# A change to a kernel

A Trainium2 kernel in raw Bass. Each change is traced through the code before it is run; then its result is given, and at the end why.

## The inputs

From the reference program:

~~~python
D_MODEL = 1024
BATCH = 1
SEQ = 512
DEPTH = 2
D_MIX = D_MODEL
N_DIRS = 2
DN_HEADS = 4
DN_DK = 128
DN_DV = 128
DN_KEY = DN_HEADS * DN_DK
DN_VAL = DN_HEADS * DN_DV
DN_CONV = 5
DN_CHUNK = 64
HY_WIDTH = D_MIX - DN_VAL
HY_ORDER = 2
HY_SHORT = 3
HY_EMB = 33
HY_FILTER_HIDDEN = 64
HY_DIRS = 2
HY_FAST_DECAY_PCT = 0.3
HY_SLOW_DECAY_PCT = 1.5
HY_DECAY_TARGET = 1e-2
D_FF = 2816
RMS_EPS = 1e-6
_O_Q = DN_KEY
_O_K = 2 * DN_KEY
_O_V = _O_K + DN_VAL
_O_Z = _O_V + DN_VAL
_O_B = _O_Z + N_DIRS * DN_HEADS
_O_A = _O_B + N_DIRS * DN_HEADS
D_IN = _O_A + 3 * HY_WIDTH
IN_SPLITS = (_O_Q, _O_K, _O_V, _O_Z, _O_B, _O_A)
N_MIXERS = 2
N_ATTN_LAYERS = (DEPTH + 1) // 2
N_POOL_LAYERS = DEPTH // 2
GRID_W = 64
EPS = 1e-6
HEAD_DIM = 64
N_HEADS = D_MODEL // HEAD_DIM
N_KV_HEADS = 4
GQA_GROUP = N_HEADS // N_KV_HEADS
Q_BLOCK = 128
ROPE_THETA = 10000.0
ROPE_PAIRS = HEAD_DIM // 4
QKV_DIM = (N_HEADS + 2 * N_KV_HEADS) * HEAD_DIM
POOL_WINDOWS = (2, 4, 8, 16)
MEM_LEN = 256
def setup_inputs(seed=0):
    out = dict(first_inputs(seed))
    for name, value in second_inputs(seed + 1).items():
        if name != "x":
            out[name + "_2"] = value
    return out
def setup_inputs(seed=0):
    import zlib
    import numpy as np
    out = dict(_drawn_inputs(seed))
    spreads = {}
    factors = {'ffn1_norm': 2.858,
     'dn_norm': 4.247,
     'hy_f_freq': 7.313,
     'hy_norm': 2.939,
     'ffn2_norm': 4.752,
     'attn_norm_2': 5.619,
     'attn_q_gain_2': 8.0,
     'attn_k_gain_2': 8.0,
     'xattn_norm_2': 7.494,
     'mem_norm_2': 5.213,
     'ffn_conv_b_2': 8.218,
     'pool_norm_2': 2.741,
     'pool_scale_2': 2.694,
     'ffn_norm_2': 3.156}
    for name, (base, spread) in spreads.items():
        noise = np.random.default_rng([zlib.crc32(name.encode()), seed]).standard_normal(out[name].shape)
        drawn = base * np.exp(spread * noise) if base else spread * noise
        out[name] = __import__('jax').numpy.asarray(drawn.astype(out[name].dtype))
    for name, factor in factors.items():
        out[name] = (out[name] * factor).astype(out[name].dtype)
    return out
~~~

## The kernel

This version passes the check below. Parts that the changes do not touch are left out, as marked.

~~~python
import math
from contextlib import ExitStack, contextmanager
import numpy as np
import concourse.bass as bass
from concourse import mybir
F32 = mybir.dt.float32
F32R = mybir.dt.float32r
ACT = mybir.ActivationFunctionType
ALU = mybir.AluOpType
AXIS = mybir.AxisListType
P = 128
T = 512
D = 1024
DEPTH = 2
KD = D // P
TT = T // P
# ... lines 17 to 21 left out
HY = 512
HYT = HY // P
ORDERS = 2
HY_CONV = 3
EMB = 33
HID = 64
# ... lines 28 to 32 left out
POOL_WINDOWS = (2, 4, 8, 16)
# ... lines 34 to 59 left out
    def sem(self, what):
        if what not in self.made:
            self.made[what] = self.sems.enter_context(self.nc.semaphore(f"{self.name}_{what}"))
        return self.made[what]
# ... lines 64 to 88 left out
    def sem(self, what):
        return self.stage.sem(self.prefix + what)
class Steps:
    def __init__(self, eng, sem):
        self.eng, self.sem, self.count, self.base = eng, sem, 0, 0
    def then_wait(self, ins):
        ins.then_inc(self.sem, 1)
        self.count += 1
        self.eng.wait_ge(self.sem, self.base + self.count)
    @contextmanager
    def loop(self, i, turns, per_turn):
        before, self.base, self.count = self.base + self.count, self.base + self.count + i * per_turn, 0
# ... lines 101 to 116 left out
class Early:
    def __init__(self, nc, ctx, m, name, src, first, slots=(0, 1), kind=None, ahead=AHEAD):
        self.nc, self.m, self.src, self.first, self.slots, self.kind = nc, m, src, first, slots, kind
# ... lines 120 to 123 left out
    def load(self, sp, S, turns=None):
# ... lines 125 to 132 left out
    def split_act(self, act, S, used=None, slot=0):
# ... lines 134 to 138 left out
    def split_dve(self, dve, S, slot=0):
# ... lines 140 to 143 left out
    def second_act(self, act, S, used=None):
        if self.kind in ("pairs", "rows"):
            self.split_act(act, S, used, 1)
    def second_dve(self, dve, S):
        if self.kind in ("pairs", "rows"):
            self.split_dve(dve, S, 1)
    def products(self, pe, S, mean=None):
# ... lines 151 to 164 left out
        elif self.kind == "rows":
# ... lines 166 to 181 left out
    def out_products(self, pe, S, slot, j, tiles=range(KD // 2, KD), start=True):
# ... lines 183 to 188 left out
class Ring:
# ... lines 190 to 195 left out
    def loads(self, sp, S, src, first, turns, base, width=UNIT):
# ... lines 197 to 201 left out
    def begin_act(self, act, nc, S):
        act.sem_inc(S.sem("w_hi0"), 1)
        if self.early.kind is not None:
            act.sem_inc(S.sem("w_hi1"), 1)
# ... lines 206 to 208 left out
    def begin_dve(self, dve, nc, S):
        dve.sem_inc(S.sem("w_split0"), 1)
        if self.early.kind is not None:
            dve.sem_inc(S.sem("w_split1"), 1)
        else:
            self.split_dve(dve, nc, S, 1, 0)
    def split_act(self, act, nc, S, slot, turn, width=UNIT):
# ... lines 216 to 218 left out
    def split_dve(self, dve, nc, S, slot, turn, width=UNIT):
# ... lines 220 to 225 left out
def square_dve(nc, m, steps, d, done=None):
    steps.then_wait(nc.vector.tensor_tensor(m.sq[:, :], m.x[:, d, :], m.x[:, d, :], ALU.mult))
    last = nc.vector.tensor_tensor(m.ssq[:, :], m.ssq[:, :], m.sq[:, :], ALU.add)
# ... lines 229 to 240 left out
def refine_rsqrt(nc, steps, y, root, square, tmp, eps=EPS):
    steps.then_wait(nc.vector.reciprocal(y, root))
    steps.then_wait(nc.vector.tensor_tensor(tmp, y, y, ALU.mult))
    steps.then_wait(nc.vector.scalar_tensor_tensor(tmp, square, eps, tmp, op0=ALU.add, op1=ALU.mult))
# ... lines 245 to 253 left out
def residual_dve(dve, nc, m, S, steps, d, psum, scale, gain, free=None):
# ... lines 255 to 257 left out
    if free is not None:
        dve.sem_inc(free, 1)
# ... lines 260 to 265 left out
def pair_pe(pe, nc, m, S, ring, i, base, x_tiles, first=None, free="pair_free", after=None, bank=0, slots=(0, 1)):
# ... lines 267 to 280 left out
def free_banks(dve, S, free="pair_free"):
    for slot in range(2):
        dve.sem_inc(S.sem(f"{free}{slot}"), 1)
# ... lines 284 to 339 left out
def gated_ffn(nc, m, early, name, w_pair, pair_first, w_down, down_first, scale, own_gain, gain, then, inner=None):
# ... lines 341 to 348 left out
    with Stage(nc, name) as S:
# ... lines 350 to 533 left out
        def _(dve):
# ... lines 535 to 537 left out
            for b in range(2):
                dve.sem_inc(S.sem(f"down_free{b}"), 1)
# ... lines 540 to 544 left out
            def gated_plain(slot, i):
# ... lines 546 to 550 left out
                dve.sem_inc(S.sem(f"banks_free{slot}"), 1)
# ... lines 552 to 669 left out
def conv_ffn(nc, m, early, name, w_pair, pair_first, w_down, down_first, scale, gain, then, conv_column):
# ... lines 671 to 673 left out
    with Stage(nc, name) as S:
# ... lines 675 to 749 left out
        def _(dve):
# ... lines 751 to 754 left out
            for b in range(2):
                dve.sem_inc(S.sem(f"down_free{b}"), 1)
            inverse_dve(dve, nc, m, S, steps)
            def turn(i, next_width):
                for slot in range(2):
# ... lines 760 to 769 left out
                    dve.sem_inc(S.sem(f"banks_free{slot}"), 1)
# ... lines 771 to 822 left out
        last = nc.tensor.matmul(m.bank[7][:, at + t:at + t + 1], ssq[:, t * P:(t + 1) * P], m.inv_d[:, 0:1],
                                start=True, stop=True)
# ... lines 825 to 830 left out
def rows_pe(pe, nc, m, S, ring, turn, banks, x_tile, tiles, waits=None, ahead=0):
    for slot in range(2):
        pe.wait_ge(S.sem(f"w_split{slot}"), turn + 1)
        for t, k4 in [(t, k4) for k4 in range(4) for t in range(tiles)] if slot == 0 else \
# ... lines 835 to 846 left out
            if k4 == 3:
                last.then_inc(S.sem(f"rows{slot}"), 1)
def attention(nc, m, io, early, gain, out_early, then):
# ... lines 850 to 864 left out
    with ExitStack() as ctx:
        o_region(nc, ctx, m, "a")
        with Stage(nc, "attn") as S:
# ... lines 868 to 883 left out
            ident = S.sb("ident", [P, P], F32R)
# ... lines 885 to 921 left out
            def _(pe):
                def rows(c, t, slot, first=0):
# ... lines 924 to 929 left out
                    last.then_inc(S.sem(f"rows{slot}"), 1)
# ... lines 931 to 933 left out
                for t in range(TT):
                    rows(0, t, 0, AHEAD_ROWS)
                weights_of(0, 1)
                for t in range(TT):
                    rows(0, t, 1)
                pe.wait_ge(S.sem("inverted"), 1)
                weights_of(1, 0)
                for t in range(TT):
                    rows(1, t, 0)
                weights_of(1, 1)
                for t in range(TT):
                    rows(1, t, 1)
                    if t == 1:
                        pe.wait_ge(S.sem("row_lo"), TT)
                        pe.wait_ge(S.sem("v_out"), TT)
                        for kv in range(A_KV):
                            for tt in range(TT):
                                src = k_rot[:, tt, kv, 0:2, :].rearrange("p two d -> p (two d)")
                                last = nc.tensor.matmul(m.bank[kv][:, tt * P:(tt + 1) * P], src, ident[:, :],
                                                        start=True, stop=True)
                            last.then_inc(S.sem("k_turned"), 1)
                for kv in range(A_KV):
                    pe.wait_ge(S.sem("k_moved"), kv + 1)
                    for tt in range(TT):
                        src = k_rot[:, tt, kv, 2:4, :].rearrange("p two d -> p (two d)")
                        last = nc.tensor.matmul(m.bank[kv][:, tt * P:(tt + 1) * P], src, ident[:, :],
# ... lines 960 to 962 left out
                for t in range(2):
                    pe.wait_ge(S.sem("k_moved"), A_KV + t + 1)
                    rows(2, t, 0)
                weights_of(2, 1)
                for t in range(2):
                    rows(2, t, 1)
                pe.wait_ge(S.sem("raw_out"), 1)
                rows(2, 2, 0)
                rows(2, 2, 1)
                def turn(h):
# ... lines 973 to 976 left out
                    for t in range(TT):
                        src = rot[:, h % 2, h // 2, t, :, :].rearrange("p two d -> p (two d)")
                        last = nc.tensor.matmul(m.bank[2][:, t * P:(t + 1) * P], src, ident[:, :], start=True, stop=True)
                    last.then_inc(S.sem("turned"), 1)
# ... lines 981 to 989 left out
                def turn_c(h):
# ... lines 991 to 993 left out
                    nc.tensor.transpose(m.bank[3][0:TT, 0:P], c_col[:, TT * h:TT * h + TT], m.ident[:, :])\
# ... lines 995 to 1017 left out
                for i in range(LAST):
                    if i + 1 < A_HEADS:
                        turn(i + 1)
                    for half in range(2):
# ... lines 1022 to 1028 left out
                        if i == 0:
                            if half == 0:
                                pe.wait_ge(S.sem("raw_out"), 2)
                            rows(2, 3, half)
# ... lines 1033 to 1037 left out
            def _(act):
# ... lines 1039 to 1078 left out
                nc.scalar.activation(ident[:, :], m.ident[:, :], ACT.Copy)
# ... lines 1080 to 1116 left out
                for i in range(LAST):
                    for half in range(2):
# ... lines 1119 to 1125 left out
                        if half == 0:
# ... lines 1127 to 1143 left out
                            if i in (A_HEADS, A_HEADS + 1):
                                slot = i - A_HEADS
                                out_early.split_act(act, S, (S.sem(f"rows{slot}"), 3 * TT), slot)
# ... lines 1147 to 1172 left out
            def _(dve):
# ... lines 1174 to 1256 left out
                def move_queries(h):
                    dve.wait_ge(S.sem("turned"), h + 1)
# ... lines 1259 to 1311 left out
def cross_attention(nc, m, io, i, early, gain, out_early, then):
# ... lines 1313 to 1315 left out
    with ExitStack() as ctx:
# ... lines 1317 to 1324 left out
        with Stage(nc, f"xproj{i}") as S:
# ... lines 1326 to 1352 left out
            def turned_bank(st):
                return m.bank[6 + st]
# ... lines 1355 to 1357 left out
            def _(pe):
# ... lines 1359 to 1399 left out
                def turn_weights(h):
# ... lines 1401 to 1405 left out
                    for st in range(MT):
                        for t in range(TT):
                            last = nc.tensor.transpose(turned_bank(st)[:, t * P:(t + 1) * P],
                                                       prob[:, h % 2, t, st * P:(st + 1) * P], m.ident[:, :])
                        last.then_inc(S.sem("turned"), 1)
# ... lines 1411 to 1451 left out
            def _(act):
# ... lines 1453 to 1457 left out
                def exponentials(h, halves=(0, 1)):
                    for half in halves:
                        act.wait_ge(S.sem("max_done"), 2 * h + half + 1)
                        if h >= 2:
                            act.wait_ge(S.sem("turned"), 2 * (h - 1))
# ... lines 1463 to 1466 left out
                def turned_out(h):
                    for st in range(MT):
                        act.wait_ge(S.sem("turned"), 2 * h + st + 1)
                        if h >= 2:
                            act.wait_ge(S.sem("o_done"), 2 * (h - 1))
                        nc.scalar.activation(prob_t[:, h % 2, st, :], turned_bank(st)[:, :], ACT.Copy)\
# ... lines 1473 to 1497 left out
                for c in range(2):
                    for slot in range(2):
                        act.wait_ge(S.sem(f"rows{slot}"), MT * (c + 1))
# ... lines 1501 to 1525 left out
            def _(dve):
# ... lines 1527 to 1546 left out
                nc.vector.tensor_tensor(m.diag[:, :, :], for_heads(m.ident[:, :], TT), over_heads(m.mem_rinv[:, 0:TT], P),
# ... lines 1548 to 1577 left out
                def turned_rests(h):
                    for st in range(MT):
                        dve.wait_ge(S.sem("turned_out"), 2 * h + st + 1)
                        nc.vector.tensor_tensor(prob_t_lo[:, h, st, :], turned_bank(st)[:, :],
# ... lines 1582 to 1643 left out
def pool_mixer(nc, m, io, i, early, gain, then):
    scale_column = column2(m, i, C2_SCALE)
    with Stage(nc, "pool") as S:
# ... lines 1647 to 1649 left out
        rows = S.sb("rows", [P, len(POOL_WINDOWS), TT, 2 * P])
# ... lines 1651 to 1657 left out
        def _(pe):
# ... lines 1659 to 1661 left out
            def windowed(g):
                pe.wait_ge(S.sem("scaled"), TT * (g + 1))
                pe.wait_ge(S.sem(f"band{g}"), 16)
                for j in range(2):
# ... lines 1666 to 1668 left out
                    for a, b, blocks in pool_segments():
                        for t in blocks:
                            at = a - (t * P - REACH)
                            last = nc.tensor.matmul(m.bank[4 + d % 3][:, a:b], rows[:, g, t, j * P:(j + 1) * P],
# ... lines 1673 to 1680 left out
            pe.sem_inc(S.sem("mapped"), 2)
# ... lines 1682 to 1689 left out
        def _(act):
            token_root_act(act, nc, m, S)
            act.wait_ge(S.sem("inverted"), 1)
            def scaled(g):
                act.wait_ge(S.sem("mapped"), g + 1)
                for t in range(TT):
                    nc.scalar.activation(rows[:, g, t, :], m.bank[2 * (g % 2) + t // 2][:, t % 2 * 2 * P:(t % 2 + 1) * 2 * P],
# ... lines 1697 to 1731 left out
def mixer_in(nc, m, early, io, L, qkv_t, z_t, hy_t, fold, hid, gates, taps):
    first = L * 14
    col = lambda at: m.cols[:, L * N_COLS + at:L * N_COLS + at + 1]
    with Stage(nc, f"mixin{L}") as S:
# ... lines 1736 to 1741 left out
        ba_t = place("ba_t", [16, T])
        sqs = place("sqs", [P, 4, T])
        feats, w1, w23, vec = place("feats", [EMB, T]), place("w1", [EMB, P]), place("w23", [HID, 2 * P]), place("vec", [P, 4])
        arg, turns_, layer = place("arg", [P, T]), place("turns", [P, T]), place("layer", [P, T])
        raw = m.normed
        values = gate_values(nc, m, S, gates, L)
        half = T // 2
        folded = nc.alloc_sbuf_tensor_at(f"mixin{L}_folded", [P, 2, HYT, half], F32, offset=m.o_at)
        def bank_of(n):
            return m.bank[n % 4]
        @S.block.sync
        def _(sp):
            sp.dma_start(ba[:, :], io["w_ba"][L]).then_inc(S.sem("ba_loaded"), 16)
            for dst, src in ((feats[:, :], io["c_feats"]), (w1[:, :], io["hy_f_w1"][L]), (w23[:, :], io["hy_f_w23"][L]),
# ... lines 1756 to 1761 stand in the diff
            for dst, src in ((w[0:HID, 0, :], io["hy_f_wout"][L][0]), (w[HID:P, 0, :], io["hy_f_wout"][L][1]),
# ... lines 1763 to 1770 stand in the diff
            values.pe = pe
            def pair(turn, first=None):
                def after(slot):
                    tile = 2 * (2 * turn + slot - 2)
                    if 0 <= tile < 2 * HEADS:
                        values.pe_squares(sqs, range(tile, tile + 2))
                pair_pe(pe, nc, m, S, ring, turn, 0, h_tile, first=first, after=after)
            def network(n):
                if n:
                    pe.wait_ge(S.sem("hidden"), n)
                    nc.tensor.matmul(m.bank[6][:, :], w23[:, (n - 1) * P:n * P], layer[0:HID, :], start=True, stop=True)\
# ... lines 1782 to 1795 left out
            for t in range(TT):
                last = nc.tensor.transpose(m.bank[5][:, t * 16:(t + 1) * 16], ba_t[:, t * P:(t + 1) * P],
                                           m.ident[0:16, 0:16])
            last.then_inc(S.sem("ba_turned"), 1)
# ... lines 1800 to 1804 left out
            network(1)
            pair(5)
            network(2)
            pair(6)
            pe.wait_ge(S.sem("sums_out"), 1)
            pe.wait_ge(S.sem("reduced"), 3)
            for n in range(4):
                pe.wait_ge(S.sem("folded_value"), n // 2 + 1)
                for c in range(HYT):
# ... lines 1814 to 1819 stand in the diff
            ring.begin_act(act, nc, S)
            root_act(act, nc, m, S)
            act.wait_ge(S.sem("ba_loaded"), 16)
            nc.scalar.activation(ba_hi[:, :], ba[:, :], ACT.Copy).then_inc(S.sem("ba_hi"), 1)
            def finish(n):
                if n < 12:
                    act.wait_ge(S.sem("convolved"), n + 1)
                    nc.scalar.activation(qkv_t[:, n, :], mid[:, n % 4, :], ACT.Silu).then_inc(S.sem("qkv_out"), 1)
                    if n < 2 * HEADS:
# ... lines 1829 to 1835 left out
            def sine(n):
# ... lines 1837 to 1839 left out
                else:
                    half = T // 2
                    nc.scalar.activation(hid[0:HID, :], arg[0:HID, :], ACT.Sin)
                    nc.scalar.activation(hid[HID:P, 1:half], arg[HID:P, half:T - 1], ACT.Sin)
                    nc.scalar.activation(hid[HID:P, half:T], arg[HID:P, 0:half], ACT.Sin)
# ... lines 1845 to 1876 left out
        def _(dve):
            steps = Steps(dve, S.sem("dve_steps"))
            values.dve = dve
            ring.begin_dve(dve, nc, S)
            free_banks(dve, S)
            inverse_dve(dve, nc, m, S, steps)
            dve.wait_ge(S.sem("ba_hi"), 1)
            nc.vector.tensor_tensor(ba_lo[:, :], ba[:, :], ba_hi[:, :].bitcast(F32), ALU.subtract)\
                .then_inc(S.sem("ba_split"), 1)
            def tap(dst, src, shift, weight):
# ... lines 1887 to 1893 stand in the diff
                    for i, (shift, w) in enumerate(((-2, 0), (-1, 1), (1, 3), (2, 4))):
                        last = tap(mid[:, n % 4, :], src, shift, col(C_DNCONV + DN_CONV * n + w))
                        if i < 3:
                            steps.then_wait(last)
                    last.then_inc(S.sem("convolved"), 1)
                elif n >= 16:
                    h = n - 16
                    dve.wait_ge(S.sem("mid_tap"), n - 3)
                    for shift, w in ((-1, 0), (1, 2)):
                        steps.then_wait(tap(hy_t[:, h, :], src, shift, col(C_HYCONV + HY_CONV * h + w)))
# ... lines 1904 to 1909 left out
                steps.then_wait(nc.vector.tensor_scalar(arg[:, :], m.bank[6][:, :], vec[:, n:n + 1], vec[:, 3:4],
                                                        ALU.add, ALU.mult))
                steps.then_wait(nc.vector.tensor_scalar(turns_[:, :], arg[:, :], 1 / (2 * math.pi), MAGIC, ALU.mult, ALU.add))
                steps.then_wait(nc.vector.tensor_scalar(turns_[:, :], turns_[:, :], -MAGIC, None, ALU.add))
                for part in (-TURN_HI, -TURN_LO):
                    steps.then_wait(nc.vector.scalar_tensor_tensor(arg[:, :], turns_[:, :], part, arg[:, :],
                                                                   op0=ALU.mult, op1=ALU.add))
                nc.vector.tensor_scalar(arg[:, :], arg[:, :], PI_BELOW, -PI_BELOW, ALU.min, ALU.max)\
                    .then_inc(S.sem("reduced"), 1)
# ... lines 1919 to 1924 stand in the diff
                    dve.wait_ge(S.sem("convolved"), min(n - 1, 12))
                nc.vector.tensor_tensor(dst, bank_of(n)[:, :], m.rb[:, :], ALU.mult).then_inc(S.sem("raw"), 1)
                if j:
                    dve.wait_ge(S.sem("raw"), n + 1)
                    dve.sem_inc(S.sem(f"pair_free{slot}"), 1)
                if n == 5:
                    dve.wait_ge(S.sem("ba_done"), 1)
                    nc.vector.tensor_tensor(ba_t[:, :], m.bank[4][0:16, :], m.rb[0:16, :], ALU.mult)\
                        .then_inc(S.sem("ba_out"), 1)
                if n in SINES:
# ... lines 1935 to 1942 stand in the diff
                        nc.vector.tensor_tensor(folded[:, i, :, :], hy_t[:, 0:HYT, 0:half],
                                                hy_t[:, 0:HYT, half:T][:, :, ::-1], op).then_inc(S.sem("folded_value"), 1)
                if n == 13:
                    values.dve_first(steps)
                if n == 14:
                    values.dve_lengths(steps)
                if n == 15:
# ... lines 1950 to 1956 stand in the diff
    N = 2 * HEADS * TT
    a, neg = gates.tmp[:, 0], gates.tmp[:, 1]
    def dve_first(steps):
        dtb = m.cols[:, L * N_COLS + C_DTB:L * N_COLS + C_DTB + 8].unsqueeze(1).broadcast_to([P, TT, 8])
        v.dve.wait_ge(S.sem("raw_gates"), 1)
        steps.then_wait(nc.vector.tensor_tensor(a, gates.raw[:, :, 8:16], dtb, ALU.add))
        steps.then_wait(nc.vector.tensor_scalar(neg, a, -1.0, None, ALU.mult))
        nc.vector.tensor_tensor(gates.tmp[:, 2], a, neg, ALU.min).then_inc(S.sem("minus_abs"), 1)
# ... lines 1965 to 1990 left out
    def act_raw(bank):
        v.act.wait_ge(S.sem("ba_turned"), 1)
# ... lines 1993 to 2042 left out
def delta_places(nc, m, L):
# ... lines 2044 to 2047 left out
    at = m.hy_at + TT * HY * 4
# ... lines 2049 to 2055 left out
def first_turn(nc, m, gates, made, qkv_t):
# ... lines 2057 to 2084 left out
        for l, b in enumerate(lanes):
            act.wait_ge(S.sem("gap_signs"), l + 1)
            nc.scalar.activation(b.across[:, :, :], b.across[:, :, :], ACT.Exp)
            nc.scalar.activation(b.down[:, :, :], b.down[:, :, :], ACT.Exp, scale=-1.0)
    def pe_keys(pe, S):
        for l, b in enumerate(lanes):
            pe.wait_ge(S.sem("gaps"), l + 1)
            for h in range(HEADS):
                k = qkv_t[:, HEADS + h, b.chunk * P:(b.chunk + 1) * P]
# ... lines 2094 to 2099 stand in the diff
        def placed(name, shape):
            at = (nc.sbuf_base + 31) // 32 * 32
            return S.sb(name, shape), at
        table = S.sb("dft", [P, DFT_COLS])
        spec, spec_at = placed("spec", [P, ORDERS, 2, TT, HY])
        w, fade = taps_from
        w_at, fade_at = m.w_raw_at, m.w_raw_at + UNIT * 4
        assert nc.sbuf_base <= m.w_raw_at
        def view(at, n, width):
# ... lines 2109 to 2114 left out
        size = 2 * TT * HY * 4
        both = over("both", [P, ORDERS, 2, TT, HY], m.o_at)
        prod = [over(f"prod{o}", [P, 2, TT, HY], m.o_at, o * size) for o in range(ORDERS)]
        rows = over("rows", [P, ORDERS, TT, HY], m.hy_at, HYT * T * 4)
        z = fold[:, :, :, :].rearrange("p a t c -> p (a t) c")
        skip = over("skip", [1, ORDERS * HY], spec_at)
        gates_back = over("gates_back", [P, 2 * HYT, half], spec_at, size + 2 * HYT * half * 4)
        tmp = over("tmp", [P, 4, HY], fade_at)
        odd_part = over("odd_part", [P, 2, HY], w_at)
# ... lines 2124 to 2130 stand in the diff
            for i in range(3):
                sp.dma_start(table[:, 2048 * i:2048 * (i + 1)], io["c_dft"][:, 2048 * i:2048 * (i + 1)])\
                    .then_inc(S.sem(f"dft{i}"), 16)
        @S.block.gpsimd
        def _(pool):
            nc.gpsimd.tensor_copy(gates_back[:, :, :], hy_t[:, HYT:3 * HYT, half:T][:, :, ::-1])\
# ... lines 2137 to 2156 stand in the diff
                        last = nc.tensor.matmul(bank[:, :], m.ident[0:1, :], skip[:, o * HY:(o + 1) * HY],
                                                start=False, stop=True)
                last.then_inc(S.sem("taps"), 1)
# ... lines 2160 to 2166 stand in the diff
                                                (lag_cos, lag_sin)[part][:, t, f * P:(f + 1) * P],
                                                both[:, o, part, t, :], start=(t % 2 == 0), stop=(t % 2 == 1))
                    last.then_inc(S.sem(("even_lags", "odd_lags")[odd]), 1)
            def forward(o, f):
                n = o * TT + f
                if n >= 2:
                    pe.wait_ge(S.sem("multiplied"), n - 1)
                for part, table_ in enumerate((plus, minus)):
                    for t in range(2):
                        last = nc.tensor.matmul(m.bank[4 + 2 * (n % 2) + part][:, :], table_[:, t, f * P:(f + 1) * P],
                                                fold[:, (part + ODD[f]) % 2, t, :], start=(t == 0), stop=(t == 1))
                last.then_inc(S.sem("forward"), 1)
            def backward(o, *tiles):
# ... lines 2180 to 2185 stand in the diff
                                pe.wait_ge(S.sem("multiplied"), o * TT + f + 1)
                            i = (part + ODD[f]) % 2
                            last = nc.tensor.matmul(m.bank[2 * t + part][:, :],
# ... lines 2189 to 2205 stand in the diff
                if k == 2:
                    pe.wait_ge(S.sem("combined"), 2 * TT)
                spectrum(0, k)
            pe.wait_ge(S.sem("dft1"), 16)
            forward(0, 0)
            forward(0, 1)
            spectrum(1, 0)
            forward(0, 2)
            spectrum(1, 1)
# ... lines 2215 to 2221 stand in the diff
            for f in range(TT):
                if f == 1:
                    pe.wait_ge(S.sem("spectrum_out"), 8)
                forward(1, f)
            backward(1, 0)
            turn0.pe_spread(pe, S)
            backward(1, 1)
# ... lines 2229 to 2237 stand in the diff
                if n >= 2:
                    act.wait_ge(S.sem("spectrum_out"), n - 1)
                nc.scalar.activation(odd_lags[:, n % 2, :], lag_bank(n, 1)[:, :], ACT.Copy)\
                    .then_inc(S.sem("odd_out"), 1)
            odd_moved(0)
            odd_moved(1)
            for n in range(2, 7):
                odd_moved(n)
            for o in range(ORDERS):
                if o:
                    odd_moved(7)
                for t in range(2):
                    act.wait_ge(S.sem("convolved1"), 2 * o + t + 1)
                    if o:
                        act.wait_ge(S.sem("unfolded"), t + 1)
                    nc.scalar.activation(odd_part[:, t, :], m.bank[2 * t + 1][:, :], ACT.Copy)\
                        .then_inc(S.sem("odd_part"), 1)
            turn0.act_grown(act, S)
# ... lines 2256 to 2269 stand in the diff
                even, odd = lag_bank(n, 0)[:, :], odd_lags[:, n % 2, :]
                dve.wait_ge(S.sem("odd_out"), n + 1)
                dve.wait_ge(S.sem("even_lags"), n + 1)
                at_f, at_mirror = (spec[:, o, part, tile, :] for tile in (f, f + 2))
                nc.vector.tensor_tensor(at_f, even, odd, ALU.add)
                a, b = (even, odd) if part == 0 else (odd, even)
                nc.vector.tensor_tensor(at_mirror, a, b, ALU.subtract).then_inc(S.sem("spectrum_out"), 1)
            def multiply(o, f):
                n = o * TT + f
# ... lines 2279 to 2288 left out
            def gated(o, *tiles):
                for t in tiles or range(2):
# ... lines 2291 to 2297 left out
                    for i in range(2):
                        dst = tmp[:, 2 + i, :] if o == 0 else z[:, t + 2 * i, :]
                        last = nc.vector.tensor_tensor(dst, tmp[:, i, :], rows[:, o, t + 2 * i, :], ALU.mult)
# ... lines 2301 to 2312 left out
            dve.wait_ge(S.sem("spectrum_out"), 4)
            dve.wait_ge(S.sem("rows_out"), 8)
# ... lines 2315 to 2323 left out
            dve.wait_ge(S.sem("spectrum_out"), 8)
# ... lines 2325 to 2331 left out
def delta_rule(nc, m, L, z_t, qkv_t, hy_rows, gates, made, then):
    with Stage(nc, f"delta{L}", settle=True) as S:
        def over(name, at):
            return nc.alloc_sbuf_tensor_at(f"delta{L}_" + name, [P, HEADS, T], F32, offset=m.o_at + at)
        sqs, both = over("sqs", 0), over("both", KD * T * 4)
# ... lines 2337 to 2362 left out
        def sem(what, l):
            return S.sem(f"{what}{l}")
# ... lines 2365 to 2398 left out
        def _(pe):
# ... lines 2400 to 2408 left out
            def turn(bank, src, stop_sem):
                for h in range(HEADS):
                    last = nc.tensor.transpose(bank[:, h * P:(h + 1) * P], src[:, h, :], m.ident[:, :])
# ... lines 2412 to 2473 left out
            def hy_turned(c):
                pe.wait_ge(S.sem("hy_scaled"), TT)
                for t in range(TT):
                    last = nc.tensor.transpose(hy_bank[c][:, t * P:(t + 1) * P], hy_rows[:, t, c * P:(c + 1) * P],
                                               m.ident[:, :])
# ... lines 2479 to 2592 left out
        def _(act):
# ... lines 2594 to 2637 left out
            def squares(n):
                for l in range(DIRS):
                    wait("o_out", l, n)
                    nc.scalar.activation(sqs[:, :, tokens(chunk(l, n))], both[:, :, tokens(chunk(l, n))], ACT.Square)\
                        .then_inc(sem("squared", l), 1)
            def hy_root():
                act.wait_ge(S.sem("hy_summed"), TT)
                nc.scalar.activation(stat[:, 1, :], stat[:, 0, :], ACT.Sqrt, scale=1.0 / HY, bias=m.eps[:, 0:1])\
# ... lines 2646 to 2698 left out
        def _(dve):
# ... lines 2700 to 2760 left out
            def first_factor(n):
                for l, b in enumerate(lanes):
                    wait("x_moved", l, n)
                    nc.vector.tensor_tensor(b.p[0][:, :, :], for_heads(m.ident[:, :]), b.x[:, :, :], ALU.subtract)\
# ... lines 2765 to 2779 left out
            def state(n):
# ... lines 2781 to 2791 left out
                for l, b in enumerate(lanes):
                    wait("o_done", l, n)
                    o = both[:, :, tokens(chunk(l, n))]
# ... lines 2795 to 2799 left out
            def gated(n, l):
                wait("o_out", l, n)
                t = tokens(chunk(l, n))
                nc.vector.scalar_tensor_tensor(z_t[:, :, t], both[:, :, t], norm_weight, z_t[:, :, t],
# ... lines 2804 to 2811 left out
            def inverse(n):
# ... lines 2813 to 2815 left out
                for l in range(DIRS):
                    nc.vector.tensor_tensor(diag[l][:, :, :], for_heads(m.ident[:, :]),
# ... lines 2818 to 2829 left out
            def hy_inverse():
                dve.wait_ge(S.sem("hy_root"), 1)
                steps.then_wait(nc.vector.tensor_scalar(stat[:, 3, :], stat[:, 0, :], 1.0 / HY, None, ALU.mult))
                refine_rsqrt(nc, steps, stat[:, 2, :], stat[:, 1, :], stat[:, 3, :], m.rtmp[:, 8:8 + TT])
                dve.sem_inc(S.sem("hy_inverse"), 1)
# ... lines 2835 to 2888 left out
def persistent(nc, ctx):
# ... lines 2890 to 2911 left out
    m.ident = sb("ident", [P, P])
# ... lines 2913 to 2933 left out
    m.bank = [ctx.enter_context(nc.psum_tensor(f"bank{b}", [P, T], F32)) for b in range(8)]
# ... lines 2935 to 2942 left out
def begin(nc, m, io, gain, then):
    with Stage(nc, "begin") as S:
# ... lines 2945 to 2951 left out
        def _(sp):
# ... lines 2953 to 2962 left out
            sp.dma_start(m.ident[:, :], io["c_ident"]).then_inc(S.sem("consts"), 16)
# ... lines 2964 to 3043 left out
def final_norm(nc, m, name, which, out):
    with Stage(nc, name, settle=True) as S:
# ... lines 3046 to 3059 left out
        def _(dve):
            steps = Steps(dve, S.sem("dve_steps"))
            token_inverse_dve(dve, nc, m, S, steps)
            nc.vector.tensor_tensor(m.diag[:, :, :], for_heads(m.ident[:, :], TT), over_heads(m.rinv[:, 0:TT], P),
# ... lines 3064 to 3069 left out
def mixer(nc, m, io, L, early, gain, out_early, then):
    with ExitStack() as ctx:
# ... lines 3072 to 3077 left out
        gates.sum, gates.last, gates.to_end = sb("sum", [P, TT, 8]), sb("last", [P, TT, 8]), sb("to_end", [P, TT, 8])
# ... lines 3079 to 3085 left out
        with ExitStack() as inner:
# ... lines 3087 to 3089 left out
            fold = nc.alloc_sbuf_tensor_at(f"mix{L}_fold", [P, 2, 2, HY], F32, offset=m.hy_at)
            made = delta_places(nc, m, L)
            taps = (nc.alloc_sbuf_tensor_at(f"mix{L}_taps_w", [P, 2, ORDERS * HY], F32, offset=m.w_raw_at),
                    nc.alloc_sbuf_tensor_at(f"mix{L}_fade", [P, TT, HY], F32, offset=m.w_raw_at + UNIT * 4))
            mixer_in(nc, m, early, io, L, qkv_t, z_t, hy_t, fold, m.sq, gates, taps)
            hy_rows = hyena(nc, m, io, L, hy_t, fold, m.sq, taps, first_turn(nc, m, gates, made, qkv_t))
# ... lines 3096 to 3098 left out
def program(nc, io, out):
    with ExitStack() as ctx:
# ... lines 3101 to 3105 left out
        for L in range(DEPTH):
# ... lines 3107 to 3115 left out
            else:
                qkv = early("qkv", "w_qkv", 0, kind="rows")
# ... lines 3118 to 3156 left out
def _constants():
# ... lines 3158 to 3183 left out
    deltas = np.abs(np.linspace(math.log(1e-2) / 1.5, math.log(1e-2) / 0.3, HY, dtype=f32))
    fwd = np.exp(-t * deltas).astype(f32)
    c["c_fade"] = fwd[lags].reshape(TT, P, HY).transpose(1, 0, 2)
    c["c_back"] = np.tile(np.exp(deltas / f32(T - 1)), (HID, ORDERS)).astype(f32)
# ... lines 3188 to 3201 left out
def _layout(i):
    f32 = np.float32
    a = dict(_constants())
    both = range(DEPTH)
    a["x_t"] = _features(i["x"][0])
    a["mem_t"] = _features(i["mem_2"][0])
    a["w_gu1"] = np.concatenate([_gate_up(i["ffn1_w_gate"][l], i["ffn1_w_up"][l]) for l in both])
    a["w_gu2"] = np.concatenate([_gate_up(i["ffn2_w_gate"][l], i["ffn2_w_up"][l]) for l in both])
    a["w_gu3"] = np.concatenate([_gate_up(i["ffn_w_up_2"][l][:, :D_FF], i["ffn_w_up_2"][l][:, D_FF:]) for l in both])
    a["w_down1"] = np.concatenate([_halves(i["ffn1_w_down"][l]) for l in both])
    a["w_down2"] = np.concatenate([_halves(i["ffn2_w_down"][l]) for l in both])
    a["w_down3"] = np.concatenate([_halves(i["ffn_w_down_2"][l]) for l in both])
    w = i["w_in"]
    a["w_in"] = np.concatenate([_pairs(np.concatenate([w[l][:, :2048], w[l][:, 2064:]], 1)) for l in both])
    a["w_ba"] = np.stack([w[l][:, 2048:2064].reshape(KD, P, 16).transpose(1, 0, 2).reshape(P, KD * 16) for l in both])
    a["w_out"] = np.concatenate([_pairs(i["w_out"][l]) for l in both])
# ... lines 3218 to 3220 left out
    a["hy_f_wout"] = i["hy_f_wout"].reshape(DEPTH, HID, DIRS, ORDERS * HY).transpose(0, 2, 1, 3)
    a["hy_skip"] = i["hy_skip"].reshape(DEPTH, 1, ORDERS * HY)
    cols1 = np.concatenate([np.concatenate([
# ... lines 3224 to 3228 left out
        np.broadcast_to(i["dn_dt_bias"][l].reshape(1, 8), (P, 8))], 1) for l in both], 1)
    mix = (i["attn_norm_2"][0], i["pool_norm_2"][0])
    cols2 = np.concatenate([np.concatenate([
# ... lines 3232 to 3234 left out
        .reshape(4, 2, NF, P).transpose(3, 2, 1, 0).reshape(P, -1)], 1) for l in both], 1)
# ... lines 3236 to 3244 left out
    a["w_xattn"] = np.concatenate([x for l in both for x in (
        _pairs(i["xattn_w_q_2"][l]), _rows(i["xattn_w_kv_2"][l][:, D:]), _pairs(i["xattn_w_kv_2"][l][:, :D]))])
    a["w_xattn_o"] = np.concatenate([_pairs(i["xattn_w_o_2"][l]) for l in both])
# ... lines 3248 to 3254 left out
    io = {k: nc.dram_tensor("in_" + k, v.shape, F32, kind="ExternalInput").ap() for k, v in arrays.items()}
# ... lines 3256 to 3260 left out
~~~

## The check

Each version is built for the chip and then run in the instruction-level simulator with its race detector on. The run must end, and the outputs must be finite and agree with the reference within bounds. A version can fail by a data race, a semaphore race, a deadlock, NaN or inf, wrong values, a read of memory that it has not written, or a refusal by the build. The simulator fills memory that was never written with NaN and refuses most reads of bytes that still belong to an earlier tile.

## Change 1, to the kernel above

~~~diff
--- before.py
+++ after.py
@@ -1756,6 +1756,8 @@
                              (vec[:, :], io["hy_f_vec"][L])):
                 sp.dma_start(dst, src).then_inc(S.sem("net_loaded"), 16)
             sp.dma_start(m.masks[:, :, :, :], io["c_masks"]).then_inc(S.sem("masks"), 16)
+            sp.wait_ge(S.sem("ba_turned"), 1)
+            sp.dma_start(ba_t[0:1, :], io["hy_skip"][L][:, 0:HY]).then_inc(S.sem("skip_loaded"), 16)
             ring.loads(sp, S, io["w_in"], first + 2, 6, 1)
             w, fade = taps
             sp.wait_ge(S.sem("w_split0"), 7)
@@ -1763,8 +1765,9 @@
                              (w[0:HID, 1, :], io["hy_f_wout"][L][0]), (w[HID:P, 1, :], io["c_back"])):
                 sp.dma_start(dst, src).then_inc(S.sem("taps_loaded"), 16)
             sp.wait_ge(S.sem("w_split1"), 7)
-            sp.dma_start(fade[:, :, :], io["c_fade"]).then_inc(S.sem("taps_loaded"), 16)
-            sp.wait_ge(S.sem("taps_loaded"), 80)
+            sp.dma_start(fade[:, :, :], io["c_fade"]).then_inc(S.sem("fade_loaded"), 16)
+            sp.wait_ge(S.sem("taps_loaded"), 64)
+            sp.wait_ge(S.sem("fade_loaded"), 16)
         @S.block.tensor
         def _(pe):
             h_tile = lambda k: (m.h_hi[:, k, :], m.h_lo[:, k, :])
@@ -1814,6 +1817,9 @@
                     last = nc.tensor.transpose(m.bank[4 + n][:, c * P:(c + 1) * P],
                                                folded[:, n // 2, c, n % 2 * P:(n % 2 + 1) * P], m.ident[:, :])
                 last.then_inc(S.sem("value_turned"), 1)
+            pe.wait_ge(S.sem("w_ready"), 1)
+            pe.wait_ge(S.sem("skip_loaded"), 16)
+            first_tap(nc, m, hid, taps[0], ba_t[0:1, :])
         @S.block.scalar
         def _(act):
             values.act = act
@@ -1887,7 +1893,12 @@
                 a, b = max(0, -shift), T - max(0, shift)
                 return nc.vector.scalar_tensor_tensor(dst[:, a:b], src[:, a + shift:b + shift], weight, dst[:, a:b],
                                                       op0=ALU.mult, op1=ALU.add)
-            def taps(n):
+            def tap_weights():
+                w = taps[0]
+                dve.wait_ge(S.sem("taps_loaded"), 64)
+                steps.then_wait(nc.vector.tensor_tensor(w[HID:P, 0, :], w[HID:P, 0, :], w[HID:P, 1, :], ALU.mult))
+                nc.vector.tensor_scalar(w[HID:P, 1, :], w[HID:P, 0, :], -1.0, None, ALU.mult).then_inc(S.sem("w_ready"), 1)
+            def conv_taps(n):
                 src = raw[:, n % 2, :]
                 if n < 12:
                     dve.wait_ge(S.sem("mid_tap"), n + 1)
@@ -1919,6 +1930,9 @@
             nc.vector.memset(hid[HID:P, 0:1], 0.0)
             for n in range(28):
                 turn, slot, j = n // 4, n // 2 % 2, n % 2
+                if n == 27:
+                    conv_taps(26)
+                    tap_weights()
                 dve.wait_ge(S.sem(f"w_used{slot}" if j else f"tile_done{slot}"), turn + 1)
                 dst = z_t[:, n - 12, :] if 12 <= n < 16 else raw[:, n % 2, :]
                 if n >= 2:
@@ -1935,8 +1949,8 @@
                     reduce(SINES.index(n))
                 if n == 20:
                     values.dve_last(steps)
-                if n:
-                    taps(n - 1)
+                if 0 < n < 27:
+                    conv_taps(n - 1)
                 if n == 20:
                     dve.wait_ge(S.sem("qkv_out"), 12)
                     for i, op in enumerate((ALU.add, ALU.subtract)):
@@ -1950,7 +1964,7 @@
                     values.dve_softplus(steps)
                 if j and turn < 6:
                     ring.split_dve(dve, nc, S, slot, turn + 1)
-            taps(27)
+            conv_taps(27)
 def gate_values(nc, m, S, gates, L):
     v = Group()
     n = gates.norm
@@ -2094,6 +2108,14 @@
                 nc.tensor.matmul(b.ahead[:, h * P:(h + 1) * P], k, k, start=True, stop=True)
     v.dve_steps, v.dve_gaps, v.pe_spread, v.pe_keys, v.act_grown = dve_steps, dve_gaps, pe_spread, pe_keys, act_grown
     return v
+def tap_bank(m, n, i):
+    return m.bank[i if n == 0 else 4 + 2 * (n % 2) + i]
+def first_tap(nc, m, hid, w, skip):
+    for i in range(2):
+        out = tap_bank(m, 0, i)[:, :]
+        nc.tensor.matmul(out, hid[:, 0:P], w[:, i, 0:HY], start=True, stop=False)
+        nc.tensor.matmul(out, m.ident[0:1, :], skip, start=False, stop=True)
+TURNED = (4, 5, 8, 9, 6, 7, 10, 11)
 def hyena(nc, m, io, L, hy_t, fold, hid, taps_from, turn0):
     with Stage(nc, f"hyena{L}", settle=True) as S:
         half = T // 2
@@ -2124,7 +2146,9 @@
         odd_lags = m.normed
         SPEC = [(f, part) for f in range(2) for part in range(2)]
         def lag_bank(n, odd):
-            return m.bank[(4 if n == 7 else 0) + 2 * (n % 2) + odd]
+            return m.bank[(2 if n == 6 else 6 if n == 7 else 2 * (n % 2)) + odd]
+        def turned_bank(i):
+            return m.bank[2 + i % 4]
         @S.block.sync
         def _(sp):
             sp.dma_start(skip[:, :], io["hy_skip"][L]).then_inc(S.sem("skip_loaded"), 16)
@@ -2137,20 +2161,23 @@
                 .then_inc(S.sem("turned_back"), 1)
         @S.block.tensor
         def _(pe):
-            def turned(n):
+            def turned(i):
+                n = TURNED[i]
+                if i >= 4:
+                    pe.wait_ge(S.sem("rows_out"), i - 3)
                 for c in range(HYT):
                     if n % TT < 2:
                         src = hy_t[:, n // TT * HYT + c, n % TT * P:(n % TT + 1) * P]
                     else:
                         src = gates_back[:, (n // TT - 1) * HYT + c, (n % TT - 2) * P:(n % TT - 1) * P]
-                    last = nc.tensor.transpose(m.bank[n % 8][:, c * P:(c + 1) * P], src, m.ident[:, :])
+                    last = nc.tensor.transpose(turned_bank(i)[:, c * P:(c + 1) * P], src, m.ident[:, :])
                 last.then_inc(S.sem("rows_turned"), 1)
             def taps(n):
                 o, t = n // TT, n % TT
                 if n >= 2:
                     pe.wait_ge(S.sem("combined"), n - 1)
                 for i in range(2):
-                    bank = m.bank[4 + 2 * (n % 2) + i]
+                    bank = tap_bank(m, n, i)
                     last = nc.tensor.matmul(bank[:, :], hid[:, t * P:(t + 1) * P], w[:, i, o * HY:(o + 1) * HY],
                                             start=True, stop=(t != 0))
                     if t == 0:
@@ -2160,7 +2187,7 @@
             def spectrum(o, k):
                 n, (f, part) = 4 * o + k, SPEC[k]
                 if n >= 2:
-                    pe.wait_ge(S.sem("spectrum_out"), n - 1)
+                    pe.wait_ge(S.sem("spectrum_out"), n if n == 6 else n - 1)
                 for odd in (1, 0):
                     for t in (2 * odd, 2 * odd + 1):
                         last = nc.tensor.matmul(lag_bank(n, odd)[:, :],
@@ -2180,6 +2207,8 @@
                 for t in tiles or range(2):
                     if o:
                         pe.wait_ge(S.sem("unfolded"), t + 1)
+                    else:
+                        pe.wait_ge(S.sem("spectrum_out"), 7 if t else 5)
                     for part in (1, 0):
                         for f in range(TT):
                             if t == 0 and part == 1:
@@ -2189,17 +2218,18 @@
                                                     (plus_back, minus_back)[i][:, f, t * P:(t + 1) * P],
                                                     prod[o][:, i, f, :], start=(f == 0), stop=(f == TT - 1))
                         last.then_inc(S.sem(f"convolved{part}"), 1)
-            for n in range(TT, 3 * TT):
-                if n == 6:
+            pe.sem_inc(S.sem("taps"), 1)
+            for i in range(2 * TT):
+                if i == 4:
                     pe.wait_ge(S.sem("turned_back"), 1)
-                turned(n)
-            pe.wait_ge(S.sem("w_ready"), 1)
-            pe.wait_ge(S.sem("skip_loaded"), 16)
-            pe.wait_ge(S.sem("rows_out"), 4)
-            for n in range(2 * TT):
+                turned(i)
+            for n in range(1, 2 * TT):
+                if n == 2:
+                    pe.wait_ge(S.sem("rows_out"), 8)
+                if n == TT:
+                    pe.wait_ge(S.sem("skip_loaded"), 16)
                 taps(n)
             pe.wait_ge(S.sem("dft0"), 16)
-            pe.wait_ge(S.sem("rows_out"), 8)
             for k in range(4):
                 if k == 0:
                     pe.wait_ge(S.sem("combined"), TT)
@@ -2215,7 +2245,6 @@
             forward(0, 3)
             spectrum(1, 2)
             pe.wait_ge(S.sem("dft2"), 16)
-            pe.wait_ge(S.sem("spectrum_out"), 7)
             backward(0)
             spectrum(1, 3)
             pe.wait_ge(S.sem("folded"), 2)
@@ -2229,9 +2258,9 @@
             turn0.pe_keys(pe, S)
         @S.block.scalar
         def _(act):
-            for n in range(TT, 3 * TT):
-                act.wait_ge(S.sem("rows_turned"), n // TT * TT)
-                nc.scalar.activation(rows[:, n // TT - 1, n % TT, :], m.bank[n % 8][:, :], ACT.Copy)\
+            for i, n in enumerate(TURNED):
+                act.wait_ge(S.sem("rows_turned"), i + 1)
+                nc.scalar.activation(rows[:, n // TT - 1, n % TT, :], turned_bank(i)[:, :], ACT.Copy)\
                     .then_inc(S.sem("rows_out"), 1)
             def odd_moved(n):
                 act.wait_ge(S.sem("odd_lags"), n + 1)
@@ -2256,14 +2285,11 @@
         @S.block.vector
         def _(dve):
             steps = Steps(dve, S.sem("dve_steps"))
-            steps.then_wait(nc.vector.tensor_tensor(w[HID:P, 0, :], w[HID:P, 0, :], w[HID:P, 1, :], ALU.mult))
-            nc.vector.tensor_scalar(w[HID:P, 1, :], w[HID:P, 0, :], -1.0, None, ALU.mult).then_inc(S.sem("w_ready"), 1)
             def combine(n):
                 o, t = n // TT, n % TT
                 dve.wait_ge(S.sem("taps"), n + 1)
                 for i in range(2):
-                    last = nc.vector.tensor_tensor(both[:, o, i, t, :], m.bank[4 + 2 * (n % 2) + i][:, :], fade[:, t, :],
-                                                   ALU.mult)
+                    last = nc.vector.tensor_tensor(both[:, o, i, t, :], tap_bank(m, n, i)[:, :], fade[:, t, :], ALU.mult)
                 last.then_inc(S.sem("combined"), 1)
             def spectrum(o, k):
                 n, (f, part) = 4 * o + k, SPEC[k]
~~~

### Trace

1. Hunks in order.
 - mixin SP: new wait on `ba_turned`, then a DMA of `hy_skip` into `ba_t[0:1, :]` (new semaphore `skip_loaded`), placed before `ring.loads`.
 - mixin SP tail: the fade DMA moves to `fade_loaded`; the end waits become 64 and 16.
 - mixin PE tail: waits on `w_ready` and `skip_loaded`, then `first_tap` into banks 0 and 1.
 - mixin DVE: new `tap_weights`; `taps` becomes `conv_taps`; tile 26 moves to the front of n = 27.
 - New helpers `tap_bank`, `first_tap`, `TURNED`.
 - hyena: `lag_bank(6)` on banks 2, 3 and `lag_bank(7)` on 6, 7; `turned_bank` on banks 2 to 5; PE order, `rows_out`, `spectrum_out` and `skip_loaded` waits; ACT order; the DVE weight preparation removed.

2. First hunk, SP queue. The order is now: net loads, masks, `sp.wait_ge(S.sem("ba_turned"), 1)`, the skip DMA, then `ring.loads(sp, S, io["w_in"], first + 2, 6, 1)`. A wait on SP holds every later instruction of that queue. Question: can `ba_turned` reach 1 without anything that `ring.loads` fetches?

3. What does `ring.loads` fetch? `first = L * 14`, so one layer has 14 units. `w_in` joins columns 0..2047 and 2064..3599, which is 3584 columns, or 28 tiles of 128. That is two tiles a unit, two units a turn, seven turns. The DVE loop agrees: `for n in range(28)` with `turn = n // 4`. Turn 0 is units `first` and `first + 1`, held early. The call starts at `first + 2` for 6 turns with base 1, so it fetches turns 1 to 6. The body of `Ring.loads` is left out, but this count uses all 14 units exactly once.

4. What raises `ba_turned`? The only printed increment is on the last of the four PE transposes, whose source is `ba_t[:, t * P:(t + 1) * P]`. `ba_t` is produced by DVE under `if n == 5:`, by the `tensor_tensor` from `m.bank[4][0:16, :]` with `.then_inc(S.sem("ba_out"), 1)`. The PE lines just before the transposes are left out. A transpose that gives the right gates must read `ba_t` after that write, so it must stand behind `ba_out`.

5. What does DVE need to reach n = 5? By hand:
 - n = 0: turn 0, slot 0, j = 0; waits `tile_done0` ≥ 1. Early weights satisfy it.
 - n = 1: j = 1; waits `w_used0` ≥ 1. At the end of the trip `if j and turn < 6` runs `ring.split_dve(dve, nc, S, 0, 1)`, the split of the turn-1 weights of slot 0. Its body is left out, but its input is the data of unit `first + 2`.
 - n = 2, 3: the same on slot 1.
 - n = 4: turn 1, slot 0; waits `tile_done0` ≥ 2, which needs PE to finish a first tile of turn 1.
 - n = 5: waits `w_used0` ≥ 2, again from `pair(1)`, and only then comes the write of `ba_t`.
 So the write needs turn 1 whatever the split's exact waits are.

6. The cycle: SP waits for `ba_turned`; `ba_turned` needs `ba_t`; `ba_t` needs DVE at n = 5; n = 5 needs turn-1 products on PE; those need the split turn-1 weights; those need the DMA of unit `first + 2`, which sits behind SP's wait. Could another queue load these units? The printed call is on `sp`, and it is the only place with `first + 2`. Could Early hold turn 1 as well? Then the call with base 1 would have started at a later unit. Neither escape survives. In the code before the change nothing stood between the masks and `ring.loads`, so the loads started at once. The Trainium skill on hangs names exactly this kind: an unsatisfiable set of semaphore waits.

7. The skip bytes themselves. The DMA writes 512 floats to partition 0 of `ba_t`, shape [1, 512] from `hy_skip[L][:, 0:HY]`, also [1, 512]. The transposes would have read the old data before `ba_turned`. Whether `folded` at `m.o_at` covers `ba_t` depends on the left-out `place` lines; no finding there.

8. Tap weights. `w` rows are loaded by four DMAs of 16, so `taps_loaded` ≥ 64 is the full count of that semaphore, and fade now has its own, which keeps its increments out of the 64. The multiply waits through `steps`, and the last one raises `w_ready`. Operands `w[HID:P, 0]` and `w[HID:P, 1]` both start at partition 64, so they share a quadrant.

9. `conv_taps`: calls run for 0..25 in trips 1..26, 26 at the front of trip 27, and 27 after the loop. Each tile appears once. `raw[:, 26 % 2]` is slot 0 and trip 27 writes slot 1, so there is no overlap.

10. `first_tap` and `hid`. PE waits for `w_ready`, which follows `conv_taps(26)`, whose `mid_tap` ≥ 23 comes from ACT. Whether ACT's last `Sin` lies before that tap depends on `SINES` and the left-out ACT loop, so this stays undecided. Banks 0 and 1 were last read at n = 24 and 25, earlier on DVE than `w_ready`, so they are free.

11. hyena banks. `turned` i = 4..7 waits `rows_out` ≥ i − 3, that is 1..4, matching the reuse of banks 2..5. `taps(1)` uses banks 6, 7; `taps(2)` uses 4, 5 after `rows_out` ≥ 8. `pe.sem_inc(S.sem("taps"), 1)` stands in for tap 0, so `combine(0)` finds its count. `lag_bank(6)` reuses banks 2, 3 of n = 5, covered by `spectrum_out` ≥ 6. `backward(0)` writes banks 0, 1 after 5 (n = 4 was their last user) and 2, 3 after 7. These counts hold.

12. Weighing: step 6 is met in the first mixer stage, on every schedule, before `first_tap` or any of hyena runs. The undecided ordering of `hid` in step 10 would come later and is only possible. The forecast is a deadlock: SP waits for `ba_turned` while PE, ACT and DVE wait for the turn-1 weights queued behind it.

Verdict before the run: it deadlocks (chance of passing: 3 in 100).

### Result

The version deadlocked.

~~~text
DeadlockException: Deadlock detected!
simulate(): machine quiescent with 13 timeline(s) still parked — deadlock:
  Core 0: DVE waits for ACT, ACT waits for SP, SP waits for PE, PE waits for DVE.
  The program has branches, so an instruction said to be still to come may never run.
  Core 0: DVE is stuck at I-2746 (TensorTensor, kernel.py:221): mixin0_w_hi0 (Sem206) is 1 and must be >= 2. ACT I-2538 (Activation, kernel.py:217) would add 1, but ACT is stuck at it; 5 more instructions would add to it.
  Core 0: ACT is stuck at I-2538 (Activation, kernel.py:217): mixin0_w_loaded0 (Sem181) is 0 and must be >= 16. SP I-1714 (DMACopy, 
~~~

## Trying a fix

Step 6 found this cycle. `mixin0_w_hi0` stands at 1, below DVE's 2; ACT lacks `mixin0_w_loaded0` (0, needs 16). SP's own line is cut, but the chain has SP waiting for PE. The repair must queue `ring.loads` before the `ba_turned` wait, keeping wait and DMA.

~~~diff
--- before.py
+++ after.py
@@ -1757,7 +1757,7 @@
                 sp.dma_start(dst, src).then_inc(S.sem("net_loaded"), 16)
             sp.dma_start(m.masks[:, :, :, :], io["c_masks"]).then_inc(S.sem("masks"), 16)
+            ring.loads(sp, S, io["w_in"], first + 2, 6, 1)
             sp.wait_ge(S.sem("ba_turned"), 1)
             sp.dma_start(ba_t[0:1, :], io["hy_skip"][L][:, 0:HY]).then_inc(S.sem("skip_loaded"), 16)
-            ring.loads(sp, S, io["w_in"], first + 2, 6, 1)
             w, fade = taps
             sp.wait_ge(S.sem("w_split0"), 7)
~~~

The turn 1 to 6 loads no longer depend on `ba_turned`, so DVE can write `ba_t` at n = 5 and PE can turn it. The skip row is needed only by `first_tap`, after the last pair, so the later DMA closes no new cycle. What remains is hidden risk: the order of ACT's last `Sin` against the read of `hid`, an overlap of `ba_t` with `folded`, and the bare `taps` increment in hyena. All three rest on left-out lines and look likely sound. Chance of passing: 82 in 100.

The patched version read memory that it had not written, or went out of bounds.

~~~text
RuntimeError: Attempt to read data for sbuf tensor mix0_hy_t (id: 65) accessed memory that's potentially conflicting with
  - hyena0_rows_3134 (line 2136, 
~~~

### A second try, on top of the first

The first fault is gone: mixin ends, and another fault that it hid now shows in hyena. A read of `mix0_hy_t` meets `hyena0_rows_3134`; the message is cut before it names the reader. `rows` starts at `m.hy_at + HYT * T * 4`, so its eight rows cover tiles 4 to 11 of `hy_t`. ACT writes n = 4 onto tile 4 after one turn, yet `turned(1)`, n = 5, still reads tiles 4 to 7, and the gpsimd copy reads the back halves of tiles 4 to 11. The line that set it off is `act.wait_ge(S.sem("rows_turned"), i + 1)`; before the change ACT waited for four turns, two of them behind `turned_back`. A repair must hold ACT's first write until turns 0 to 3, the only direct reads, and the copy are done.

~~~diff
--- before.py
+++ after.py
@@ -2259,6 +2259,7 @@
         @S.block.scalar
         def _(act):
+            act.wait_ge(S.sem("turned_back"), 1)
             for i, n in enumerate(TURNED):
-                act.wait_ge(S.sem("rows_turned"), i + 1)
+                act.wait_ge(S.sem("rows_turned"), max(i + 1, TT))
                 nc.scalar.activation(rows[:, n // TT - 1, n % TT, :], turned_bank(i)[:, :], ACT.Copy)\
                     .then_inc(S.sem("rows_out"), 1)
~~~

After four turns and the copy, no instruction reads tiles 4 to 11 of `hy_t`; turns 4 to 7 read `gates_back`. No deadlock follows: turns 0 to 3 use banks 2 to 5 without a `rows_out` wait, and the copy has no printed wait. The hidden risks are DVE order around `spectrum_out` and the bare `taps` increment, which relies on the stage end for `first_tap` to be complete. Both rest on left-out lines, so passing is likely but not certain. Chance of passing: 82 in 100.

The patched version passed the check.

The passing run confirms that both faults are gone; the patched version was not run on a chip. The last patch cures its fault but adds more order than needed. The cause's "must hold ACT's first write until turns 0 to 3" is too strong: that write covers tile 4, which turns 0 and 1 and the copy read, while turns 2 and 3 read tiles 8 to 11. Beside the `turned_back` wait, a count of 2 would serve i = 0 and 1, so these two writes wait for two turns that they do not need. No run tested the added `turned_back` wait alone.

## Why change 1 failed

An engine's stream runs in order, so a wait holds what follows it. Before the change no wait stood between the masks and `ring.loads`. The Trainium skill page on debugging hangs names an unsatisfiable set of semaphore waits as a cause of kernel hangs. A chip would hang as well; not run.

The second fault follows another rule: a write onto bytes that share an address with a live tensor has to come after every read of the old values, on whichever engine. A free PSUM bank says nothing about the SBUF destination. `rows_turned` counts turns in PE's order, so reordering them through `TURNED` also changes which reads a count vouches for. The change also lowered the count before ACT's first write from 4 to 1. In the new order the copy's end is no longer implied by the first four turns, because `turned_back` is awaited only at i = 4; hence ACT needs its own wait.

The trace in hindsight. The forecast was right for the version as changed. Step 6 decided it; ACT, which step 6 does not name, stands between DVE and the load. The counts recheck: 2048 + 1536 = 3584 columns, 28 tiles, 14 units, 7 turns; four DMAs of 16 make 64; `conv_taps(26)` waits `mid_tap` ≥ 23.

Step 4 inferred the `ba_out` wait from left-out PE lines, and the message does not show that wait. Step 5 left the body of `split_dve` open; the message puts DVE there, before the n = 5 write is reached.

Step 11 checked the banks and their counts but not where ACT writes. It missed that `rows` lies over `hy_t`, so its check of the new order was incomplete. The deadlock hid this fault until the loads were moved.

Steps 7 and 10 left the `ba_t` overlap and the `Sin` order open. The patched version keeps the skip DMA into `ba_t` and the read of `hid` in `first_tap`, and it passed in the simulator. The left-out lines that order them are still not shown.

To carry over. When a wait and a small DMA are inserted ahead of a ring's loads on one queue, trace back who raises the awaited semaphore and check that none of that work needs data those later loads fetch. When turns are reordered or a wait's count is changed, recheck each count against the reads of the destination's bytes as well as against the banks.
